# A change to a kernel

A Trainium2 kernel in raw Bass. Each change is traced through the code before it is run; then its result is given, and at the end why.

## The inputs

From the reference program:

~~~python
D_MODEL = 1024
BATCH = 1
SEQ = 512
DEPTH = 2
CHUNK = 64
D_PLE = 256
N_GROUPS = 4
GROUP_W = D_MODEL // N_GROUPS
HEAD_DIM = 64
N_HEADS_GROUP = GROUP_W // HEAD_DIM
D_FF = 2816
NORM_EPS = 1e-6
CONV_W = 4
LRU_C = 8.0
FOX_BLOCK = 128
RW_DECAY_RANK = 64
RW_A_RANK = 64
RW_GATE_RANK = 128
RW_IN_W = 3 * GROUP_W + RW_DECAY_RANK + RW_A_RANK + RW_GATE_RANK
RW_OFFSETS = (GROUP_W, 2 * GROUP_W, 3 * GROUP_W, 3 * GROUP_W + RW_DECAY_RANK,
              3 * GROUP_W + RW_DECAY_RANK + RW_A_RANK)
RW_GN_EPS = 64e-5
SW_WINDOW = 128
SW_WINDOW_CHUNKS = SW_WINDOW // CHUNK
SW_KV_HEADS = 2
KV_W = SW_KV_HEADS * HEAD_DIM
IN_WIDTHS = (GROUP_W, GROUP_W,
             GROUP_W, GROUP_W, GROUP_W, N_HEADS_GROUP,
             GROUP_W, GROUP_W, GROUP_W,
             RW_DECAY_RANK, RW_A_RANK, RW_GATE_RANK,
             GROUP_W, KV_W, KV_W)
D_IN = sum(IN_WIDTHS)
IN_OFFSETS = tuple(int(o) for o in np.cumsum(IN_WIDTHS)[:-1])
~~~

The reference program's inputs, by name, type and shape:

~~~text
x: float32 [1, 512, 1024]
p: float32 [2, 1, 512, 256]
ffn1_pre: float32 [2, 1024]
ffn1_post: float32 [2, 1024]
ffn1_wg: float32 [2, 1024, 2816]
ffn1_wu: float32 [2, 1024, 2816]
ffn1_wd: float32 [2, 2816, 1024]
mix_pre: float32 [2, 1024]
mix_post: float32 [2, 1024]
w_in: float32 [2, 1024, 2820]
lru_conv_w: float32 [2, 4, 256]
lru_conv_b: float32 [2, 256]
lru_wa: float32 [2, 4, 64, 64]
lru_ba: float32 [2, 256]
lru_wx: float32 [2, 4, 64, 64]
lru_bx: float32 [2, 256]
lru_lambda: float32 [2, 256]
fox_fb: float32 [2, 4]
rw_mu: float32 [2, 1024]
rw_w0: float32 [2, 256]
rw_w2: float32 [2, 64, 256]
rw_a0: float32 [2, 256]
rw_a2: float32 [2, 64, 256]
rw_g2: float32 [2, 128, 256]
rw_kk: float32 [2, 256]
rw_ka: float32 [2, 256]
rw_rk: float32 [2, 4, 64]
rw_ln_g: float32 [2, 256]
rw_ln_b: float32 [2, 256]
sw_sinks: float32 [2, 4]
grp_gain: float32 [2, 1024]
w_out: float32 [2, 1024, 1024]
ffn2_pre: float32 [2, 1024]
ffn2_post: float32 [2, 1024]
ffn2_wg: float32 [2, 1024, 2816]
ffn2_wu: float32 [2, 1024, 2816]
ffn2_wd: float32 [2, 2816, 1024]
pe_pre: float32 [2, 1024]
pe_wg: float32 [2, 1024, 1024]
pe_wp: float32 [2, 256, 1024]
pe_post: float32 [2, 1024]
~~~

## The kernel

This version passes the check below. Parts that the changes do not touch are left out, as marked.

~~~python
from contextlib import ExitStack
import numpy as np
import concourse.bass as bass
from concourse import mybir
F32 = mybir.dt.float32
F32R = mybir.dt.float32r
ALU = mybir.AluOpType
ACT = mybir.ActivationFunctionType
AX = mybir.AxisListType
P = 128
SEQ = 512
TB = SEQ // P
D = 1024
KD = D // P
DFF = 2816
KF = DFF // P
DEPTH = 2
GW = 256
NH = 4
HD = 64
DPLE = 256
UNIT = 2048
UP_STEPS = KF // 2
DOWN = KF // 2
FFN_UNITS = 2 * UP_STEPS + DOWN
MIX_UNITS = ["wag", "k", "r", "v", "lx", "lg", "fq", "fk", "fv", "sq", "skv"]
U_FFN1 = 0
# ... lines 28 to 35 stand in the diff
NEG = -1.0e30
CH = 64
# ... lines 38 to 52 left out
CST = {}
# ... lines 54 to 56 left out
    CST[_n] = _at
    _at += _w
NCST = _at
NCST_F32 = CST["mask4"]
N_FFN1, N_FFN1P, N_MIX, N_MIXP, N_FFN2, N_FFN2P, N_PE, N_PEP = range(8)
NORM_TILES = [KD] * 8
SQ_BASE = [sum(NORM_TILES[:n]) for n in range(len(NORM_TILES))]
Y_BASE = {N_FFN1P: 0, N_MIXP: 8, N_FFN2P: 16, N_PEP: 24}
# ... lines 65 to 78 stand in the diff
R_PREP = 4
DENSE = ["R"] * 7
# ... lines 81 to 88 left out
    pass
class Semaphores:
# ... lines 91 to 104 stand in the diff
     s.at_sc, s.at_max, s.at_es, s.at_exp, s.at_p, s.at_tr, s.at_pt, s.at_pv,
     s.at_y, s.z_mixed, s.rw_tanh, s.rw_lora, s.rw_gates, s.rw_cum, s.rw_E,
     s.rw_kkr, s.rw_sqk, s.rw_ss, s.rw_nrm, s.rw_ops, s.rw_bonus, s.rw_tr,
# ... lines 108 to 114 stand in the diff
def host_constants():
    c = np.zeros((P, NCST), np.float32)
# ... lines 117 to 137 left out
def build(nc, x_in, p_in, units, small, consts, out):
    ctx = ExitStack()
    with ctx:
        def sb(name, shape, dt=F32):
            return ctx.enter_context(nc.sbuf_tensor(name, shape, dt))
        x = sb("x", [P, KD, SEQ])
        raw = sb("raw", [P, 2, UNIT])
        whi = sb("whi", [P, 2, UNIT], F32R)
        wlo = sb("wlo", [P, 2, UNIT], F32R)
        scr = sb("scr", [P, 4, SEQ])
        sm = sb("sm", [P, NSMALL])
        cst = sb("cst", [P, NCST_F32])
        masks = sb("masks", [P, NCST - NCST_F32], mybir.dt.bfloat16)
        sd = sb("sd", [P, 4 * TB])
# ... lines 152 to 158 stand in the diff
            return nc.alloc_sbuf_tensor_at(name, [P] + shape, dt, offset=base + 4 * tile_offset)
        HALF, TOP = 16 * SEQ, 38 * SEQ + 16
        h_hi, h_lo = at("h_hi", 0, [KD, SEQ], F32R), at("h_lo", 8 * SEQ, [KD, SEQ], F32R)
        y_ffn = at("y_ffn", 0, [KD, SEQ])
# ... lines 163 to 170 stand in the diff
        fq = at("fq", o, [2, SEQ]); o += 1024
        fk = at("fk", o, [2, SEQ]); o += 1024
        fv = at("fv", o, [TB, GW]); o += 1024
# ... lines 174 to 180 left out
        kr = rt("kr", 0, [2, SEQ])
        e1, e3, e2, bg, kg, nrm, bon, gg = (rt(n, 2 + i) for i, n in enumerate(
# ... lines 183 to 186 left out
        gsd, ym = rt("gsd", 4), rt("ym", 7)
# ... lines 188 to 190 left out
        cb, prob, probT = rt("cb", 14, [2, SEQ]), rt("prob", 16, [3, SEQ]), rt("probT", 19, [2, SEQ])
        gsq = rt("gsq", 14, [6, SEQ])
        psum = ctx.enter_context(nc.psum_tensor("psum", [P, 8, SEQ], F32))
        s = make_semaphores(lambda name: ctx.enter_context(nc.semaphore(name)))
        b = Buffers()
        b.s, b.x, b.raw, b.whi, b.wlo, b.scr = s, x, raw, whi, wlo, scr
        b.psum, b.sm, b.cst, b.masks, b.sd = psum, sm, cst, masks, sd
        b.rinv, b.wf_hi, b.wf_lo, b.tiny, b.h_hi, b.h_lo = rinv, wf_hi, wf_lo, tiny, h_hi, h_lo
        b.y_ffn, b.act_hi, b.act_lo, b.y_mix, b.gate, b.p_raw = y_ffn, act_hi, act_lo, y_mix, gate, p_raw
        b.p_hi, b.p_lo, b.z, b.lx, b.lg, b.fq = p_hi, p_lo, z, lx, lg, fq
        b.fk, b.fv, b.sq, b.sk, b.sv, b.kr = fk, fv, sq, sk, sv, kr
        b.e1, b.e3, b.e2, b.bg, b.kg, b.nrm = e1, e3, e2, bg, kg, nrm
        b.bon, b.gg, b.tok, b.st, b.m1, b.av = bon, gg, tok, st, m1, av
        b.us, b.yr, b.vp, b.gsd, b.ym, b.am = us, yr, vp, gsd, ym, am
        b.tm, b.wm, b.xl, b.pm, b.xc, b.gr = tm, wm, xl, pm, xc, gr
        b.gi, b.la, b.lth, b.cb, b.prob, b.probT, b.gsq = gi, la, lth, cb, prob, probT, gsq
        load_input(nc, x_in, consts, b)
        with nc.Fori(0, DEPTH) as layer:
            run_layer(nc, layer, p_in, units, small, b)
            for sem in s.of_layer:
                nc.sync.sem_clear(sem)
# ... lines 212 to 268 stand in the diff
    z, lx, lg, fq, fk, fv, sq, sk, sv = b.z, b.lx, b.lg, b.fq, b.fk, b.fv, b.sq, b.sk, b.sv
    sm, cst, sd, rinv, tiny = b.sm, b.cst, b.sd, b.rinv, b.tiny
    V, A, T = nc.vector, nc.scalar, nc.tensor
    def vec(name, j=0, w=1):
        return sm[:, VEC[name] + j:VEC[name] + j + w]
# ... lines 274 to 279 left out
    ident, ones, bones = con("ident"), con("ones"), con("bones")
    eps, gn_eps, one = con("cols", 0, 1), con("cols", 1, 1), con("cols", 2, 1)
# ... lines 282 to 285 left out
    lam_t = [tiny[:, 4 + 2 * i:6 + 2 * i] for i in range(6)]
    f_y, f_e, f_l, ctok = (tiny[:, 16 + 16 * i:32 + 16 * i] for i in range(4))
    nsink, nmax, esink = tiny[:, 80:84], tiny[:, 84:88], tiny[:, 88:92]
# ... lines 289 to 294 stand in the diff
        sp.dma_start(sm[:, :], small[bass.ds(layer, 1)].rearrange("a p n -> (a p) n")).then_inc(s.small_in, 16)
        lu = units[bass.ds(layer, 1)].rearrange("a u p n -> (a u) p n")
        for j in range(2):
            sp.dma_start(raw[:, j, :], lu[j]).then_inc(s.raw0 if j == 0 else s.raw1, 16)
        with sp.Fori(0, NUNITS // 2 - 1) as i:
            for j in range(2):
                src = units[bass.ds(layer, 1), bass.ds(2 * i + (2 + j), 1)].rearrange("a u p n -> (a u p) n")
                sp.wait_ge(s.lo_done, 2 * i + (j + 1))
                sp.dma_start(raw[:, j, :], src).then_inc(s.raw0 if j == 0 else s.raw1, 16)
    def pool_program(pool):
        def lo(j, u):
            pool.wait_ge(s.hi_done, u + 1)
            nc.gpsimd.tensor_tensor(wlo[:, j, :], raw[:, j, :], whi[:, j, :], ALU.subtract).then_inc(s.lo_done, 1)
        with pool.Fori(0, NUNITS // 2) as i:
            for j in range(2):
                lo(j, 2 * i + j)
# ... lines 311 to 316 stand in the diff
        for t in range(TB):
            for t2 in range(t + 1):
                last = T.matmul(psum[:, 3, t * NH:(t + 1) * NH], con("tri") if t2 == t else ones,
                                f_l[:, t2 * NH:(t2 + 1) * NH], start=(t2 == 0), stop=(t2 == t))
        last.then_inc(s.c_mm, 1)
        yield
        pe.wait_ge(s.c_rdy, 1)
        for h in range(NH):
            spread(h, lambda t: ctok[:, t * NH + h:t * NH + h + 1].broadcast_to([P, P])).then_inc(s.cb_mm, 1)
        yield
        def scores(n):
            kind, h, i = n // 16, (n // 4) % 4, n % 4
# ... lines 329 to 344 left out
        def key_blocks(n):
            kind, i = n // 16, n % 4
# ... lines 347 to 356 left out
        def weigh(n):
            kind, h, i = n // 16, (n // 4) % 4, n % 4
# ... lines 359 to 380 left out
    def pe_rwkv(pe):
        for p in range(2):
            if p:
                pe.wait_ge(s.rw_done, 1)
# ... lines 385 to 388 left out
                     ).then_inc(s.rw_lora, 1)
            T.matmul(psum[:, 6, :], mat("g2", p * P, P), z[:, 1, 1:1 + SEQ], start=True, stop=True
# ... lines 391 to 398 stand in the diff
            if p == 0:
                pe.wait_ge(s.lru_gt, 2)
            for q, src in ((0, b.kr[:, 0, :]), (1, b.bg[:, :]), (3, z[:, 6 + p, 1:1 + SEQ]), (2, b.kg[:, :])):
# ... lines 402 to 411 left out
            for q in range(8):
                hh, t = q % 2, q // 2
# ... lines 414 to 450 left out
            for q in range(8):
                hh, t = q % 2, q // 2
# ... lines 453 to 455 left out
            for q in range(8):
                hh, t = q % 2, q // 2
# ... lines 458 to 496 left out
            last.then_inc(s.rw_y, 1)
            yield
            pe.wait_ge(s.rw_yE, p + 1)
# ... lines 500 to 506 stand in the diff
        for t in range(TB):
            last = T.matmul(psum[:, bank, col + t:col + t + 1], b.gsq[:, i % 6, t * P:(t + 1) * P], ones[:, 0:1],
                            start=(i in (0, 6) and t == 0), stop=(i in (5, 7) and t == TB - 1), skip_group_check=True)
        if i in (5, 7):
            last.then_inc(s.grp_mm, 1)
    def last_rstd(pe):
        pe.wait_ge(s.grp_r, 2)
        spread(6, lambda t: rinv[:, 12 + t:13 + t].broadcast_to([P, P])).then_inc(s.grp_rstd, 1)
# ... lines 515 to 525 left out
    def pe_program(pe):
        def blk(slot, n):
            return whi[:, slot, n * P:(n + 1) * P], wlo[:, slot, n * P:(n + 1) * P]
        def mm3(dst, w, a_hi, a_lo, start, stop):
            T.matmul(dst, w[0], a_hi, start=start, stop=False)
            T.matmul(dst, w[0], a_lo, start=False, stop=False)
            return T.matmul(dst, w[1], a_hi, start=False, stop=stop)
        def mm3t(dst, a_hi, a_lo, w_hi, w_lo, start, stop):
            T.matmul(dst, a_hi, w_hi, start=start, stop=False)
            T.matmul(dst, a_hi, w_lo, start=False, stop=False)
            return T.matmul(dst, a_lo, w_hi, start=False, stop=stop)
        def stat(n, k, bank):
            i = SQ_BASE[n] + k
            pe.wait_ge(s.sq_ready, i + 1)
            if k == 0 and n:
                pe.wait_ge(s.norm_sd, n)
            for t in range(TB):
                last = T.matmul(psum[:, bank, t:t + 1], scr[:, i % 4, t * P:(t + 1) * P], ones[:, 0:1],
                                start=(k == 0 and t == 0), stop=(k == NORM_TILES[n] - 1 and t == TB - 1),
                                skip_group_check=True)
            last.then_inc(s.stat_mm, 1)
        def rstd(n, bank):
            pe.wait_ge(s.norm_r, n + 1)
            if n:
                pe.wait_ge(s.rstd_used, n)
            spread(bank, lambda t: rinv[:, t:t + 1].broadcast_to([P, P])).then_inc(s.norm_rstd, 1)
        def norm(n, sbank=7, rbank=6):
            for k in range(NORM_TILES[n]):
                stat(n, k, sbank)
            rstd(n, rbank)
# ... lines 556 to 569 stand in the diff
            def gate_unit(tiles_wait):
                for k in range(KD):
# ... lines 572 to 576 left out
                last.then_inc(s.unit_done, 1)
# ... lines 578 to 637 left out
        def unit_ready(u):
            pe.wait_ge(s.lo_done, u + 1)
# ... lines 640 to 643 left out
        for m, name in enumerate(MIX_UNITS):
            u = U_MIX + m
            bank = 2 * (m % 2)
# ... lines 647 to 667 left out
            last.then_inc(s.unit_done, 1)
            if m == 4 or m == 5 or m == 7 or m == 8:
                next(rwkv)
            if m == 6 or m == 9:
# ... lines 672 to 676 left out
                    pe.wait_ge(s.rw_tok, 4)
                for g, w in enumerate(("bda", "bdx")):
# ... lines 679 to 690 stand in the diff
            next(turns[turn])
# ... lines 692 to 694 left out
        for m in range(4):
            u = U_OUT + m
            unit_ready(u)
            if m >= 2:
                pe.wait_ge(s.y_evac, Y_BASE[N_MIXP] + 2 * (m - 1))
            project(u, 2 * (m % 2)).then_inc(s.unit_done, 1)
# ... lines 701 to 730 stand in the diff
            act.wait_ge(s.at_max, n + 1)
            w = (i + 1) * P if kind == 0 else min(i + 1, 2) * P
            c = n % 4
            if kind == 1:
                A.activation(esink[:, c:c + 1], vec("sink", h), ACT.Exp, bias=nmax[:, c:c + 1]).then_inc(s.at_es, 1)
            A.activation(b.prob[:, n % 3, 0:w], b.prob[:, n % 3, 0:w], ACT.Exp, bias=nmax[:, c:c + 1],
                         accum_out=rsum[:, n:n + 1]).then_inc(s.at_exp, 1)
        def turned(n):
            kind, i = n // 16, n % 4
# ... lines 740 to 755 left out
    def act_rwkv(act):
        for p in range(2):
            act.wait_ge(s.rw_kkr, p + 1)
            A.activation(scr[:, 0, :], b.kr[:, 0, :], ACT.Square).then_inc(s.rw_sqk, 1)
            act.wait_ge(s.rw_lora, 3 * p + 1)
            A.activation(b.e3[:, :], psum[:, 4, :], ACT.Sigmoid, bias=vec("w0", p)).then_inc(s.rw_gates, 1)
            act.wait_ge(s.rw_lora, 3 * p + 2)
            A.activation(b.bg[:, :], psum[:, 5, :], ACT.Sigmoid, bias=vec("a0", p)).then_inc(s.rw_gates, 1)
            act.wait_ge(s.rw_lora, 3 * p + 3)
            A.activation(b.gg[:, :], psum[:, 6, :], ACT.Copy).then_inc(s.rw_gates, 1)
            yield
            act.wait_ge(s.rw_cum, p + 1)
            A.activation(b.e2[:, :], b.e1[:, :], ACT.Exp, scale=DECAY).then_inc(s.rw_E, 1)
# ... lines 769 to 775 stand in the diff
                act.wait_ge(s.rw_tr, 4 * p + n + 1)
                A.activation(b.tok[:, q, :, :].rearrange("p t n -> p (t n)"), psum[:, 4 + q, :], ACT.Copy
# ... lines 778 to 781 left out
            for l in range(1, 6):
                for half in range(2):
                    act.wait_ge(s.rw_P, 2 * (5 * p + l - 1) + half + 1)
                    A.activation(b.pm[:, 4 * half:4 * half + 4, :].rearrange("p q n -> p (q n)"),
                                 psum[:, 4 + 2 * half, :], ACT.Copy).then_inc(s.rw_Pe, 1)
# ... lines 787 to 790 left out
            A.activation(b.m1[:, :], psum[:, 5, :], ACT.Copy).then_inc(s.rw_m1E, 1)
            yield
            act.wait_ge(s.rw_vp, p + 1)
            A.activation(b.vp[:, :, :].rearrange("p q n -> p (q n)"), psum[:, 6, :], ACT.Copy).then_inc(s.rw_vpE, 1)
# ... lines 795 to 797 left out
            act.wait_ge(s.rw_y, p + 1)
            A.activation(b.yr[:, :], psum[:, 7, :], ACT.Copy).then_inc(s.rw_yE, 1)
            yield
            act.wait_ge(s.rw_ym, p + 1)
# ... lines 802 to 808 stand in the diff
        act.wait_ge(s.lru_y, 2)
        for i, k in enumerate(SPLIT_ORDER[:6]):
            A.activation(b.gsq[:, i, :], YG[k // 2](k % 2), ACT.Square).then_inc(s.grp_sq, 1)
        yield
        act.wait_ge(s.grp_mm, 1)
        A.activation(sd[:, 0:12], psum[:, 3, 0:12], ACT.Sqrt, bias=eps, scale=1.0 / GW).then_inc(s.grp_sd, 1)
        yield
        yield
        act.wait_ge(s.rw_y, 2)
# ... lines 818 to 823 left out
    def act_program(act):
        steps = [0]
        def link(ins):
            steps[0] += 1
            ins.then_inc(s.act_step, 1)
            act.wait_ge(s.act_step, steps[0])
# ... lines 830 to 834 left out
        def hi_u(u):
            if u < NUNITS:
                hi(u % 2, 16 * (u // 2 + 1), u - 1 if u >= 2 else None)
        def square(n, k, src):
            i = SQ_BASE[n] + k
            if i >= 4:
                act.wait_ge(s.stat_mm, i - 3)
            A.activation(scr[:, i % 4, :], src, ACT.Square).then_inc(s.sq_ready, 1)
        def root(n, bank, width):
            act.wait_ge(s.stat_mm, SQ_BASE[n] + NORM_TILES[n])
            if n:
                act.wait_ge(s.norm_r, n)
            A.activation(sd[:, 0:TB], psum[:, bank, 0:TB], ACT.Sqrt, bias=eps, scale=1.0 / width).then_inc(s.norm_sd, 1)
        def h_part(n_apply, k):
            act.wait_ge(s.h_f, n_apply + 1)
            A.activation(h_hi[:, k, :], scr[:, n_apply % 4, :], ACT.Copy).then_inc(s.h_hi_rdy, 1)
        def norm_of_x(n, upd, apply0):
# ... lines 852 to 857 stand in the diff
                hi_u(0)
            for k in range(KD):
                h_part(apply0 + k, k)
            if n == N_FFN1:
                hi_u(1)
        def ffn(f):
            u0 = ubase(f)
            n_post = (N_FFN1P, N_FFN2P)[f]
            with act.Fori(0, UP_STEPS) as i:
                act.wait_ge(s.unit_done, 2 * i + (u0 + 1))
                act.wait_ge(s.act_f, i + (UP_STEPS * f + 1))
                A.activation(scr[:, 0:2, :], psum[:, 0:2, :], ACT.Silu).then_inc(s.silu_done, 1)
                hi(u0 % 2, 16 * i + 16 * ((u0 + 2) // 2 + 1), None)
                act.wait_ge(s.act_f, i + (UP_STEPS * f + 2))
                A.activation(act_hi[:, bass.ds(2 * i, 2), :], scr[:, 2:4, :], ACT.Copy).then_inc(s.act_hi_rdy, 1)
# ... lines 873 to 882 stand in the diff
                A.activation(y_ffn[:, d, :], psum[:, d, :], ACT.Copy,
                             scale=vec(("ffn1_post", "ffn2_post")[f], d)).then_inc(s.y_evac, 1)
            hi_u(d0 + DOWN + 1)
            root(n_post, 0, D)
        act.sem_inc(s.silu_done, 1)
        def lru_gates(j):
            for g, (dst, bias) in enumerate(((b.gr, "ba"), (b.gi, "bx"))):
# ... lines 890 to 892 left out
                A.activation(dst[:, :], psum[:, 4 + g, :], ACT.Sigmoid, bias=vec(bias, j)).then_inc(s.lru_gt, 1)
# ... lines 894 to 908 left out
        A.activation(lam_t[1], lam_t[0], ACT.Exp, scale=-1.0).then_inc(s.lam_e, 1)
# ... lines 910 to 912 left out
        for m, name in enumerate(MIX_UNITS):
            u = U_MIX + m
            act.wait_ge(s.unit_done, u + 1)
            bank = 2 * (m % 2)
# ... lines 917 to 946 left out
        link(A.activation(f_e, f_e, ACT.Exp, scale=-1.0))
        A.activation(f_e, f_e, ACT.Ln, bias=one).then_inc(s.f_ln, 1)
# ... lines 949 to 958 left out
        for m in range(4):
            u = U_OUT + m
            act.wait_ge(s.unit_done, u + 1)
            for j in range(2):
                d = 2 * m + j
                bank = 2 * (m % 2) + j
                square(N_MIXP, d, psum[:, bank, :])
                A.activation(y_mix[:, d, :], psum[:, bank, :], ACT.Copy, scale=vec("mix_post", d)).then_inc(s.y_evac, 1)
            hi_u(u + 2)
# ... lines 968 to 990 stand in the diff
        dve.wait_ge(s.c_rdy, 1)
        yield
        yield
        def top(n):
            kind, h, i = n // 16, (n // 4) % 4, n % 4
# ... lines 996 to 1013 left out
        def share(n):
            kind, h, i = n // 16, (n // 4) % 4, n % 4
# ... lines 1016 to 1032 left out
    def dve_rwkv(dve, link):
        for p in range(2):
            k_, r_, v_ = (z[:, 2 * m + p, 1:1 + SEQ] for m in (1, 2, 3))
            V.tensor_scalar(b.kr[:, 0, :], k_, vec("kk", p), None, ALU.mult).then_inc(s.rw_kkr, 1)
# ... lines 1037 to 1040 left out
            V.tensor_tensor(b.e3[:, :], b.e1[:, :], b.e3[:, :], ALU.subtract).then_inc(s.rw_cum, 1)
            dve.wait_ge(s.rw_gates, 3 * p + 2)
            link(V.tensor_scalar(b.kg[:, :], b.bg[:, :], vec("ka", p), kam1[:, p:p + 1], ALU.mult, ALU.add))
            link(V.tensor_tensor(b.kg[:, :], b.kg[:, :], k_, ALU.mult))
# ... lines 1045 to 1054 stand in the diff
            link(V.tensor_tensor(b.kg[:, :], b.kg[:, :], b.e2[:, :], ALU.mult))
            link(V.scalar_tensor_tensor(b.kr[:, 0, :], b.kr[:, 0, :], -1.0, b.e3[:, :], ALU.mult, ALU.mult))
            V.tensor_tensor(b.kr[:, 1, :], r_, b.e1[:, :], ALU.mult).then_inc(s.rw_ops, 1)
            yield
            dve.wait_ge(s.rw_bonus, p + 1)
            V.tensor_tensor(b.bon[:, :], psum[:, 6, :], v_, ALU.mult).then_inc(s.rw_bon, 1)
            yield
            yield
            if p == 0:
                dve.wait_ge(s.f_mm, 1)
# ... lines 1065 to 1104 left out
            for cc in range(NCH):
# ... lines 1106 to 1110 left out
                if cc < NCH - 1:
                    dve.wait_ge(s.rw_x, 7 * p + cc + 1)
                    dve.wait_ge(s.rw_s, 8 * p + cc + 1)
                    link(V.tensor_tensor(b.st[:, cc + 1, :], psum[:, 5, 0:HD], b.st[:, cc, :], ALU.add))
                    last = (cc + 1) * CH - 1
                    V.tensor_scalar(b.st[:, cc + 1, :], b.st[:, cc + 1, :], b.e1[:, last:last + 1], None, ALU.mult
                                    ).then_inc(s.rw_s, 1)
                    yield
            yield
            dve.wait_ge(s.rw_mean, p + 1)
            V.scalar_tensor_tensor(b.ym[:, :], psum[:, 4, :], -1.0 / HD, b.yr[:, :], ALU.mult, ALU.add
# ... lines 1122 to 1130 stand in the diff
            V.tensor_tensor(r_, b.ym[:, :], b.gg[:, :], ALU.mult).then_inc(s.rw_done, 1)
            dve.wait_ge(s.rw_done, p + 1)
            yield
    def group_lo(dve, i, k):
        dve.wait_ge(s.h_hi_rdy, 16 + i + 1)
        V.tensor_tensor(h_lo[:, k, :], YG[k // 2](k % 2), h_hi[:, k, :], ALU.subtract).then_inc(s.h_rdy, 1)
    def dve_groups(dve):
        yield
        dve.wait_ge(s.grp_sd, 1)
        V.reciprocal(rinv[:, 0:12], sd[:, 0:12]).then_inc(s.grp_r, 1)
# ... lines 1141 to 1149 left out
    def dve_program(dve):
        steps = [0]
        def link(ins):
            steps[0] += 1
            ins.then_inc(s.dve_step, 1)
            dve.wait_ge(s.dve_step, steps[0])
# ... lines 1156 to 1160 left out
        def apply(n, tiles, bank, apply0, gain):
            dve.wait_ge(s.norm_rstd, n + 1)
            cnt = len(tiles)
            for k in range(cnt + 1):
                if k < cnt:
                    src, g, _ = tiles[k]
# ... lines 1167 to 1178 left out
        def residual(n, y, bank, half, upd):
            dve.wait_ge(s.y_evac, Y_BASE[n] + KD)
            dve.wait_ge(s.norm_rstd, n + 1)
            for k in range(KD + 1):
                if k < KD:
                    V.scalar_tensor_tensor(y[:, k, :], y[:, k, :], 0.5 if half else 1.0, psum[:, bank, :],
                                           ALU.mult, ALU.mult).then_inc(s.dve_step, 1)
                if k >= 1:
                    dve.wait_ge(s.dve_step, steps[0] + k)
                    if k == KD:
                        dve.sem_inc(s.rstd_used, 1)
                    V.tensor_tensor(x[:, k - 1, :], x[:, k - 1, :], y[:, k - 1, :], ALU.add).then_inc(s.x_upd, 1)
            steps[0] += KD
            dve.wait_ge(s.x_upd, upd * KD)
# ... lines 1193 to 1277 left out
        next(rwkv)
        convolve(1)
# ... lines 1280 to 1285 stand in the diff
        turns = {"R": rwkv, "T": dve_attention(dve, link), "G": dve_groups(dve)}
        for turn in MERGE:
            next(turns[turn])
        dve.wait_ge(s.grp_sd, 2)
        V.reciprocal(rinv[:, 12:16], sd[:, 12:16]).then_inc(s.grp_r, 1)
# ... lines 1291 to 1296 left out
        invert(N_MIXP)
        residual(N_MIXP, y_mix, 6, False, 2)
# ... lines 1299 to 1317 stand in the diff
            sp_program(sp)
        @block.gpsimd
        def _(pool):
            pool_program(pool)
        @block.tensor
        def _(pe):
            pe_program(pe)
        @block.scalar
        def _(act):
            act_program(act)
        @block.vector
        def _(dve):
            dve_program(dve)
def kernel(**inputs):
# ... lines 1332 to 1348 left out
    for l in range(DEPTH):
        w_in = a["w_in"][l]
        todo = list(ffn_units(a["ffn1_wg"][l], a["ffn1_wu"][l], a["ffn1_wd"][l]))
        for name in MIX_UNITS:
            if name == "sq":
                w = w_in[:, 2308:2564].reshape(D, NH, HD)[:, [0, 2, 1, 3]].reshape(D, GW)
                todo.append(cols(w, 0))
            else:
# ... lines 1357 to 1364 stand in the diff
            v = _np.asarray(v).reshape(-1, P).T
            small[l, :, VEC[name]:VEC[name] + v.shape[1]] = v
# ... lines 1367 to 1380 left out
        for h in range(NH):
            r, c = HD * (h % 2), P * (h // 2) + HD * (h % 2)
            small[l, r:r + HD, SM["bda"] + c:SM["bda"] + c + HD] = a["lru_wa"][l, h]
            small[l, r:r + HD, SM["bdx"] + c:SM["bdx"] + c + HD] = a["lru_wx"][l, h]
        small[l, 0:64, SM["wa2"]:SM["wa2"] + GW] = a["rw_w2"][l]
        small[l, 64:128, SM["wa2"]:SM["wa2"] + GW] = a["rw_a2"][l]
# ... lines 1387 to 1398 stand in the diff
~~~

## The check

Each version is built for the chip and then run in the instruction-level simulator with its race detector on. The run must end, and the outputs must be finite and agree with the reference within bounds. A version can fail by a data race, a semaphore race, a deadlock, NaN or inf, wrong values, a read of memory that it has not written, or a refusal by the build. The simulator fills memory that was never written with NaN and refuses most reads of bytes that still belong to an earlier tile.

## Change 1, to the kernel above

~~~diff
--- before.py
+++ after.py
@@ -28,8 +28,9 @@
 U_MIX = FFN_UNITS
 U_OUT = U_MIX + len(MIX_UNITS)
 U_FFN2 = U_OUT + 4
-U_PE = U_FFN2 + FFN_UNITS
-NUNITS = U_PE + 5
+U_WP = U_FFN2 + FFN_UNITS
+U_WG = U_WP + 1
+NUNITS = U_WG + 4
 EPS = 1e-6
 GN_EPS = 64e-5
 DECAY = float(np.exp(-0.5))
@@ -65,14 +66,14 @@
 LAYER_SEMS = ["small_in", "raw0", "raw1", "hi_done", "lo_done", "unit_done", "sq_ready", "stat_mm", "norm_sd",
         "norm_r", "norm_rstd", "rstd_used", "h_f", "h_hi_rdy", "h_rdy", "x_upd", "silu_done",
         "act_f", "act_hi_rdy", "act_rdy", "down_d", "y_evac", "dve_step", "act_step", "tile_evac",
-        "wf_rdy", "f_mm", "f_y", "f_ln", "f_lf", "c_mm", "c_rdy", "cb_mm", "cb_rdy",
+        "wf_rdy", "f_mm", "f_t", "f_tr", "f_y", "f_ln", "f_lf", "c_mm", "c_rdy", "cb_mm", "cb_rdy",
         "lam_e", "lam_sp", "lru_xc", "lru_mm", "lru_gt", "lru_a", "lru_t", "lru_s", "lru_poly", "lru_th",
         "lru_y", "at_s", "at_sc", "at_max", "at_es", "at_exp", "at_p", "at_tr", "at_pt", "at_pv",
         "at_y", "z_mixed", "rw_tanh", "rw_lora", "rw_gates", "rw_cum", "rw_E", "rw_kkr", "rw_sqk", "rw_ss",
         "rw_nrm", "rw_ops", "rw_bonus", "rw_tr", "rw_tok", "rw_bon", "rw_A", "rw_am", "rw_xl", "rw_P",
         "rw_Pe", "rw_TP", "rw_updw", "rw_updt", "rw_av", "rw_avE", "rw_m1", "rw_m1E", "rw_vp", "rw_vpE", "rw_u",
-        "rw_usb", "rw_x", "rw_s", "rw_y", "rw_yE", "rw_mean", "rw_ym", "rw_ysq", "rw_var", "rw_sd",
-        "rw_done", "p_in", "p_tr", "p_hi", "p_rdy", "pt_mm", "gate_rdy", "grp_sq", "grp_mm", "grp_sd", "grp_r",
+        "rw_usb", "rw_x", "rw_s", "rw_y", "rw_yE", "rw_mean", "rw_ym", "rw_ysq", "rw_var", "rw_sd", "rw_kn", "rw_knb", "rw_gs", "rw_gsb",
+        "rw_done", "p_in", "p_hi", "p_rdy", "pt_mm", "gate_rdy", "grp_sq", "grp_mm", "grp_sd", "grp_r",
         "grp_rstd"]
 ATT_UNITS = 2 * NH * TB
 ATT_TICKS = 2 + ATT_UNITS + 4
@@ -91,14 +92,13 @@
     pass
 def make_semaphores(make):
     s = Semaphores()
-    s.in_cst, s.in_masks, s.in_tr = make("in_cst"), make("in_masks"), make("in_tr")
-    s.out_tr, s.out_f, s.out_dma = make("out_tr"), make("out_f"), make("out_dma")
-    s.in_x = [make(f"in_x{t}") for t in range(TB)]
+    s.in_cst, s.in_masks, s.out_dma = make("in_cst"), make("in_masks"), make("out_dma")
+    s.in_x = [make(f"in_x{n}") for n in range(KD // 2)]
     s.of_layer = [make(name) for name in LAYER_SEMS]
     (s.small_in, s.raw0, s.raw1, s.hi_done, s.lo_done, s.unit_done, s.sq_ready,
      s.stat_mm, s.norm_sd, s.norm_r, s.norm_rstd, s.rstd_used, s.h_f,
      s.h_hi_rdy, s.h_rdy, s.x_upd, s.silu_done, s.act_f, s.act_hi_rdy, s.act_rdy,
-     s.down_d, s.y_evac, s.dve_step, s.act_step, s.tile_evac, s.wf_rdy, s.f_mm,
+     s.down_d, s.y_evac, s.dve_step, s.act_step, s.tile_evac, s.wf_rdy, s.f_mm, s.f_t, s.f_tr,
      s.f_y, s.f_ln, s.f_lf, s.c_mm, s.c_rdy, s.cb_mm,
      s.cb_rdy, s.lam_e, s.lam_sp, s.lru_xc, s.lru_mm, s.lru_gt, s.lru_a,
      s.lru_t, s.lru_s, s.lru_poly, s.lru_th, s.lru_y, s.at_s,
@@ -108,7 +108,8 @@
      s.rw_tok, s.rw_bon, s.rw_A, s.rw_am, s.rw_xl, s.rw_P, s.rw_Pe, s.rw_TP,
      s.rw_updw, s.rw_updt, s.rw_av, s.rw_avE, s.rw_m1, s.rw_m1E, s.rw_vp,
      s.rw_vpE, s.rw_u, s.rw_usb, s.rw_x, s.rw_s, s.rw_y, s.rw_yE, s.rw_mean,
-     s.rw_ym, s.rw_ysq, s.rw_var, s.rw_sd, s.rw_done, s.p_in, s.p_tr,
+     s.rw_ym, s.rw_ysq, s.rw_var, s.rw_sd, s.rw_kn, s.rw_knb, s.rw_gs, s.rw_gsb,
+     s.rw_done, s.p_in,
      s.p_hi, s.p_rdy, s.pt_mm, s.gate_rdy, s.grp_sq, s.grp_mm, s.grp_sd, s.grp_r,
      s.grp_rstd) = s.of_layer
     return s
@@ -152,7 +153,7 @@
         rinv = sb("rinv", [P, 4 * TB])
         wf_hi = sb("wf_hi", [P, KD * NH], F32R)
         wf_lo = sb("wf_lo", [P, KD * NH], F32R)
-        tiny = sb("tiny", [P, 160])
+        tiny = sb("tiny", [P, 176])
         base = nc.sbuf_base
         sb("arena", [P, 60 * SEQ])
         def at(name, tile_offset, shape, dt=F32):
@@ -163,8 +164,8 @@
         act_hi = at("act_hi_t", HALF, [KF, SEQ], F32R)
         act_lo = at("act_lo_t", HALF + KF * SEQ, [KF, SEQ], F32R)
         y_mix, gate = at("y_mix", HALF, [KD, SEQ]), at("gate", HALF + 8 * SEQ, [KD, SEQ])
-        p_raw = at("p_raw", TOP, [TB, DPLE])
-        p_hi, p_lo = at("p_hi", TOP + 1024, [2, SEQ], F32R), at("p_lo", TOP + 2048, [2, SEQ], F32R)
+        p_raw = at("p_raw", 8 * SEQ, [2, SEQ])
+        p_hi, p_lo = at("p_hi", 10 * SEQ, [2, SEQ], F32R), at("p_lo", 12 * SEQ, [2, SEQ], F32R)
         o = HALF
         z = at("z", o, [8, SEQ + 1]); o += 8 * (SEQ + 1)
         lg = at("lg", o, [2, SEQ]); o += 1024
@@ -212,57 +213,27 @@
             nc.all_engine_barrier()
         store_output(nc, out, b)
 def load_input(nc, x_in, consts, b):
-    s, x, cst, scr, raw, psum = b.s, b.x, b.cst, b.scr, b.raw, b.psum
-    ident = cst[:, CST["ident"]:CST["ident"] + P]
-    xt = raw[:, :, :].rearrange("p a n -> p (a n)").rearrange("p (t d) -> p t d", t=TB)
+    s, scr = b.s, b.scr
     with nc.Block() as block:
         @block.sync
         def _(sp):
-            sp.dma_start(cst[:, :], consts[:, 0:NCST_F32]).then_inc(s.in_cst, 16)
             sp.dma_start(scr[:, :, :].rearrange("p a n -> p (a n)")[:, 0:NCST - NCST_F32], consts[:, NCST_F32:NCST]
                          ).then_inc(s.in_masks, 16)
-            for t in range(TB):
-                sp.dma_start(xt[:, t, :], x_in[t * P:(t + 1) * P, :]).then_inc(s.in_x[t], 16)
-        @block.tensor
-        def _(pe):
-            pe.wait_ge(s.in_cst, 16)
-            for k in range(KD):
-                for t in range(TB):
-                    if k == 0:
-                        pe.wait_ge(s.in_x[t], 16)
-                    last = nc.tensor.transpose(psum[:, k, t * P:(t + 1) * P], xt[:, t, k * P:(k + 1) * P], ident)
-                last.then_inc(s.in_tr, 1)
+            sp.dma_start(b.cst[:, :], consts[:, 0:NCST_F32]).then_inc(s.in_cst, 16)
+            for n in range(KD // 2):
+                sp.dma_start(b.x[:, 2 * n:2 * n + 2, :], x_in[:, 2 * n:2 * n + 2, :]).then_inc(s.in_x[n], 16)
         @block.vector
         def _(dve):
             dve.wait_ge(s.in_masks, 16)
             nc.vector.tensor_copy(b.masks[:, :], scr[:, :, :].rearrange("p a n -> p (a n)")[:, 0:NCST - NCST_F32])
-            for k in range(KD):
-                dve.wait_ge(s.in_tr, k + 1)
-                nc.vector.tensor_copy(x[:, k, :], psum[:, k, :])
 def store_output(nc, out, b):
-    s, x, cst, raw, psum = b.s, b.x, b.cst, b.raw, b.psum
-    ident = cst[:, CST["ident"]:CST["ident"] + P]
-    xt = raw[:, :, :].rearrange("p a n -> p (a n)").rearrange("p (t d) -> p t d", t=TB)
+    s = b.s
     with nc.Block() as block:
-        @block.tensor
-        def _(pe):
-            for t in range(TB):
-                for k in range(KD):
-                    last = nc.tensor.transpose(psum[:, 2 * t + k // 4, (k % 4) * P:(k % 4 + 1) * P],
-                                               x[:, k, t * P:(t + 1) * P], ident)
-                last.then_inc(s.out_tr, 1)
-        @block.vector
-        def _(dve):
-            for t in range(TB):
-                dve.wait_ge(s.out_tr, t + 1)
-                nc.vector.tensor_copy(xt[:, t, :].rearrange("p (a n) -> p a n", a=2),
-                                      psum[:, 2 * t:2 * t + 2, :]).then_inc(s.out_f, 1)
         @block.sync
         def _(sp):
-            for t in range(TB):
-                sp.wait_ge(s.out_f, t + 1)
-                sp.dma_start(out[t * P:(t + 1) * P, :], xt[:, t, :]).then_inc(s.out_dma, 16)
-            sp.wait_ge(s.out_dma, 16 * TB)
+            for n in range(KD // 2):
+                sp.dma_start(out[:, 2 * n:2 * n + 2, :], b.x[:, 2 * n:2 * n + 2, :]).then_inc(s.out_dma, 16)
+            sp.wait_ge(s.out_dma, 16 * (KD // 2))
 def run_layer(nc, layer, p_in, units, small, b):
     s, x, raw, whi, wlo, scr, psum = b.s, b.x, b.raw, b.whi, b.wlo, b.scr, b.psum
     h_hi, h_lo, y_ffn, y_mix, gate, act_hi, act_lo = b.h_hi, b.h_lo, b.y_ffn, b.y_mix, b.gate, b.act_hi, b.act_lo
@@ -289,6 +260,7 @@
     kam1 = tiny[:, 92:94]
     rsum = tiny[:, 96:128]
     rinv_a = tiny[:, 128:160]
+    knorm, gnorm = tiny[:, 160:168], tiny[:, 168:176]
     def ubase(stage):
         return {0: U_FFN1, 1: U_FFN2}[stage]
     def sp_program(sp):
@@ -311,6 +283,17 @@
     def spread(bank, column):
         for t in range(TB):
             last = T.matmul(psum[:, bank, t * P:(t + 1) * P], column(t), ident, start=True, stop=True)
+        return last
+    def spread_heads(bank, values):
+        for hh in range(2):
+            for t in range(TB):
+                last = T.matmul(psum[hh * HD:(hh + 1) * HD, bank, t * P:(t + 1) * P],
+                                values[:, 2 * t + hh:2 * t + hh + 1].broadcast_to([P, HD]), ident, start=True, stop=True)
+        return last
+    def head_sums(bank, src):
+        for t in range(TB):
+            last = T.matmul(psum[:, bank, 2 * t:2 * t + 2], src[:, t * P:(t + 1) * P], bones[:, 0:P:HD],
+                            start=True, stop=True)
         return last
     def pe_attention(pe):
         pe.wait_ge(s.f_lf, 1)
@@ -391,8 +374,10 @@
                      ).then_inc(s.rw_lora, 1)
             yield
             pe.wait_ge(s.rw_sqk, p + 1)
-            T.matmul(psum[:, 7, :], bones, scr[:, 0, :], start=True, stop=True).then_inc(s.rw_ss, 1)
-            yield
+            head_sums(7, scr[:, 0, :]).then_inc(s.rw_ss, 1)
+            yield
+            pe.wait_ge(s.rw_kn, p + 1)
+            spread_heads(7, knorm).then_inc(s.rw_knb, 1)
             pe.wait_ge(s.rw_ops, p + 1)
             T.matmul(psum[:, 6, :], bones, scr[:, 1, :], start=True, stop=True).then_inc(s.rw_bonus, 1)
             yield
@@ -500,7 +485,9 @@
             T.matmul(psum[:, 4, :], bones, b.yr[:, :], start=True, stop=True).then_inc(s.rw_mean, 1)
             yield
             pe.wait_ge(s.rw_ysq, p + 1)
-            T.matmul(psum[:, 5, :], bones, scr[:, 0, :], start=True, stop=True).then_inc(s.rw_var, 1)
+            head_sums(5, scr[:, 0, :]).then_inc(s.rw_var, 1)
+            pe.wait_ge(s.rw_gs, p + 1)
+            spread_heads(4, gnorm).then_inc(s.rw_gsb, 1)
             yield
     def group_sum(pe, bank, col, j, i):
         pe.wait_ge(s.grp_sq, i + 1)
@@ -556,14 +543,14 @@
         def project(u, bank, done_last=True):
             order = SPLIT_ORDER if U_OUT <= u < U_OUT + 4 else range(KD)
             for n, k in enumerate(order):
-                if u in (U_MIX, U_OUT, U_PE):
+                if u in (U_MIX, U_OUT, U_WG):
                     pe.wait_ge(s.h_rdy, h_count(u, n))
                 for j in range(2):
                     last = mm3(psum[:, bank + j, :], blk(u % 2, 2 * k + j), h_hi[:, k, :], h_lo[:, k, :],
                                n == 0, n == KD - 1)
             return last
         def h_count(u, k):
-            return {U_FFN1: 0, U_MIX: 8, U_OUT: 16, U_FFN2: 24, U_PE: 32}[u] + k + 1
+            return {U_FFN1: 0, U_MIX: 8, U_OUT: 16, U_FFN2: 24, U_WG: 32}[u] + k + 1
         def ffn(f):
             u0 = ubase(f)
             n_post = (N_FFN1P, N_FFN2P)[f]
@@ -679,12 +666,14 @@
                     T.matmul(psum[:, 4 + g, :], mat(w, j * P, P), b.xc[:, :], start=True, stop=True
                              ).then_inc(s.lru_mm, 1)
         pe.wait_ge(s.wf_rdy, 2)
+        for k in range(KD):
+            last = mm3(psum[0:NH, 7, :], (b.wf_hi[:, k * NH:(k + 1) * NH], b.wf_lo[:, k * NH:(k + 1) * NH]),
+                       h_hi[:, k, :], h_lo[:, k, :], k == 0, k == KD - 1)
+        last.then_inc(s.f_mm, 1)
+        pe.wait_ge(s.f_t, 1)
         for t in range(TB):
-            for k in range(KD):
-                c = slice(t * P, (t + 1) * P)
-                last = mm3t(psum[:, 7, t * NH:(t + 1) * NH], h_hi[:, k, c], h_lo[:, k, c],
-                            b.wf_hi[:, k * NH:(k + 1) * NH], b.wf_lo[:, k * NH:(k + 1) * NH], k == 0, k == KD - 1)
-        last.then_inc(s.f_mm, 1)
+            last = T.transpose(psum[:, 7, t * NH:(t + 1) * NH], b.probT[0:NH, 0, t * P:(t + 1) * P], ident[0:NH, 0:NH])
+        last.then_inc(s.f_tr, 1)
         pe.wait_ge(s.tile_evac, 2 * len(MIX_UNITS))
         turns = {"R": rwkv, "T": pe_attention(pe), "G": pe_groups(pe)}
         for turn in MERGE:
@@ -701,30 +690,35 @@
         norm(N_MIXP)
         norm(N_FFN2)
         ffn(1)
-        norm(N_PE)
-        pe.wait_ge(s.p_in, 16)
-        for j in range(2):
-            for t in range(TB):
-                last = T.transpose(psum[:, 4 + j, t * P:(t + 1) * P], b.p_raw[:, t, j * P:(j + 1) * P], ident)
-            last.then_inc(s.p_tr, 1)
+        unit_ready(U_WP)
+        pe.wait_ge(s.p_rdy, 1)
+        pe.wait_ge(s.y_evac, Y_BASE[N_FFN2P] + KD)
+        for d in range(KD + 2):
+            if d < KD:
+                if d >= 4:
+                    pe.wait_ge(s.y_evac, Y_BASE[N_PEP] + d - 3)
+                for k in range(2):
+                    last = mm3(psum[:, 2 + d % 4, :], blk(U_WP % 2, k * KD + d), b.p_hi[:, k, :], b.p_lo[:, k, :],
+                               k == 0, k == 1)
+                last.then_inc(s.pt_mm, 1)
+            if d == KD:
+                pe.wait_ge(s.pt_mm, KD)
+                pe.sem_inc(s.unit_done, 1)
+            if d >= 2:
+                stat(N_PE, d - 2, 7)
+        rstd(N_PE, 6)
+        pe.wait_ge(s.y_evac, Y_BASE[N_PEP] + KD)
         for m in range(4):
-            u = U_PE + m
+            u = U_WG + m
             unit_ready(u)
             if m >= 2:
                 pe.wait_ge(s.gate_rdy, 2 * (m - 1))
             project(u, 2 * (m % 2)).then_inc(s.unit_done, 1)
-        unit_ready(U_PE + 4)
-        pe.wait_ge(s.p_rdy, 2)
-        for d in range(KD):
-            if d < 4:
-                pe.wait_ge(s.gate_rdy, 4 + d + 1)
-            else:
-                pe.wait_ge(s.y_evac, Y_BASE[N_PEP] + d - 3)
-            for k in range(2):
-                last = mm3(psum[:, d % 4, :], blk((U_PE + 4) % 2, k * KD + d), b.p_hi[:, k, :], b.p_lo[:, k, :],
-                           k == 0, k == 1)
-            last.then_inc(s.pt_mm, 1)
-        norm(N_PEP)
+            if m == 1:
+                for k in range(KD):
+                    stat(N_PEP, k, 7)
+            if m == 2:
+                rstd(N_PEP, 6)
     def act_attention(act):
         def exps(n):
             kind, h, i = n // 16, (n // 4) % 4, n % 4
@@ -769,7 +763,7 @@
             A.activation(b.e3[:, :], b.e3[:, :], ACT.Exp, scale=-DECAY).then_inc(s.rw_E, 1)
             A.activation(b.e1[:, :], b.e1[:, :], ACT.Exp, scale=-DECAY).then_inc(s.rw_E, 1)
             act.wait_ge(s.rw_ss, p + 1)
-            A.activation(b.nrm[:, :], psum[:, 7, :], ACT.Sqrt).then_inc(s.rw_nrm, 1)
+            A.activation(knorm, psum[:, 7, 0:8], ACT.Sqrt).then_inc(s.rw_nrm, 1)
             yield
             yield
             for n, q in enumerate((0, 1, 3, 2)):
@@ -802,7 +796,7 @@
             A.activation(scr[:, 0, :], b.ym[:, :], ACT.Square).then_inc(s.rw_ysq, 1)
             yield
             act.wait_ge(s.rw_var, p + 1)
-            A.activation(b.gsd[:, :], psum[:, 5, :], ACT.Sqrt, bias=gn_eps, scale=1.0 / HD).then_inc(s.rw_sd, 1)
+            A.activation(gnorm, psum[:, 5, 0:8], ACT.Sqrt, bias=gn_eps, scale=1.0 / HD).then_inc(s.rw_sd, 1)
             yield
     def act_groups(act):
         act.wait_ge(s.at_y, 4)
@@ -852,6 +846,8 @@
             for k in range(KD):
                 if upd:
                     act.wait_ge(s.x_upd, KD * (upd - 1) + k + 1)
+                elif k % 2 == 0:
+                    act.wait_ge(s.in_x[k // 2], 16)
                 square(n, k, x[:, k, :])
             root(n, 7, D)
             if n == N_FFN1:
@@ -873,10 +869,16 @@
                 act.wait_ge(s.unit_done, 2 * i + (u0 + 2))
                 hi((u0 + 1) % 2, 16 * i + 16 * ((u0 + 3) // 2 + 1), None)
             d0 = u0 + 2 * UP_STEPS
+            if f == 1:
+                act.dma_start(b.p_raw[:, :, :], p_in[bass.ds(layer, 1)].rearrange("a p t n -> (a p) t n")
+                              ).then_inc(s.p_in, 16)
             with act.Fori(0, 5) as i:
                 for j in range(2):
                     act.wait_ge(s.unit_done, 2 * i + (d0 + j + 1))
                     hi((d0 + j) % 2, 16 * i + 16 * ((d0 + 2 + j) // 2 + 1), None)
+            if f == 1:
+                act.wait_ge(s.p_in, 16)
+                A.activation(b.p_hi[:, :, :], b.p_raw[:, :, :], ACT.Copy).then_inc(s.p_hi, 1)
             for d in range(KD):
                 act.wait_ge(s.down_d, KD * f + d + 1)
                 square(n_post, d, psum[:, d, :])
@@ -968,23 +970,29 @@
         root(N_MIXP, 7, D)
         norm_of_x(N_FFN2, 2, 24)
         ffn(1)
-        act.dma_start(b.p_raw[:, :, :], p_in[bass.ds(layer, 1)].rearrange("a (t p) d -> p (a t) d", p=P)
-                      ).then_inc(s.p_in, 16)
-        norm_of_x(N_PE, 3, 32)
-        for j in range(2):
-            act.wait_ge(s.p_tr, j + 1)
-            A.activation(b.p_hi[:, j, :], psum[:, 4 + j, :], ACT.Copy).then_inc(s.p_hi, 1)
+        for d in range(KD + 2):
+            if d < KD:
+                act.wait_ge(s.pt_mm, d + 1)
+                A.activation(y_mix[:, d, :], psum[:, 2 + d % 4, :], ACT.Copy).then_inc(s.y_evac, 1)
+            if d >= 2:
+                act.wait_ge(s.x_upd, 2 * KD + d - 1)
+                square(N_PE, d - 2, x[:, d - 2, :])
+        root(N_PE, 7, D)
+        for k in range(KD):
+            h_part(32 + k, k)
+        hi_u(U_WP + 2)
         for m in range(4):
-            u = U_PE + m
+            u = U_WG + m
             act.wait_ge(s.unit_done, u + 1)
+            if m < 2:
+                for k in range(4 * m, 4 * m + 4):
+                    act.wait_ge(s.y_evac, Y_BASE[N_PEP] + k + 1)
+                    square(N_PEP, k, y_mix[:, k, :])
             for j in range(2):
                 A.activation(gate[:, 2 * m + j, :], psum[:, 2 * (m % 2) + j, :], ACT.Sigmoid).then_inc(s.gate_rdy, 1)
             hi_u(u + 2)
-        for d in range(KD):
-            act.wait_ge(s.pt_mm, d + 1)
-            square(N_PEP, d, psum[:, d % 4, :])
-            A.activation(y_mix[:, d, :], psum[:, d % 4, :], ACT.Copy, scale=vec("pe_post", d)).then_inc(s.y_evac, 1)
-        root(N_PEP, 7, D)
+            if m == 1:
+                root(N_PEP, 7, D)
     def dve_attention(dve, link):
         dve.wait_ge(s.c_mm, 1)
         V.tensor_copy(ctok, psum[:, 3, 0:16]).then_inc(s.c_rdy, 1)
@@ -1045,10 +1053,10 @@
             link(V.scalar_tensor_tensor(scr[:, 1, :], r_, vec("rk", p), b.kg[:, :], ALU.mult, ALU.mult))
             yield
             dve.wait_ge(s.rw_nrm, p + 1)
-            link(V.tensor_scalar(b.nrm[:, :], b.nrm[:, :], 1e-12, None, ALU.max))
-            link(V.reciprocal(b.nrm[:, :], b.nrm[:, :]))
-            dve.wait_ge(s.rw_sqk, p + 1)
-            link(V.tensor_tensor(b.kr[:, 0, :], b.kr[:, 0, :], b.nrm[:, :], ALU.mult))
+            link(V.tensor_scalar(knorm, knorm, 1e-12, None, ALU.max))
+            V.reciprocal(knorm, knorm).then_inc(s.rw_kn, 1)
+            dve.wait_ge(s.rw_knb, p + 1)
+            link(V.tensor_tensor(b.kr[:, 0, :], b.kr[:, 0, :], psum[:, 7, :], ALU.mult))
             link(V.tensor_tensor(b.bg[:, :], b.kr[:, 0, :], b.bg[:, :], ALU.mult))
             dve.wait_ge(s.rw_E, 3 * (p + 1))
             link(V.tensor_tensor(b.bg[:, :], b.bg[:, :], b.e2[:, :], ALU.mult))
@@ -1122,9 +1130,10 @@
                                    ).then_inc(s.rw_ym, 1)
             yield
             dve.wait_ge(s.rw_sd, p + 1)
-            link(V.reciprocal(b.gsd[:, :], b.gsd[:, :]))
+            V.reciprocal(gnorm, gnorm).then_inc(s.rw_gs, 1)
             dve.wait_ge(s.rw_ym, p + 1)
-            link(V.tensor_tensor(b.ym[:, :], b.ym[:, :], b.gsd[:, :], ALU.mult))
+            dve.wait_ge(s.rw_gsb, p + 1)
+            link(V.tensor_tensor(b.ym[:, :], b.ym[:, :], psum[:, 4, :], ALU.mult))
             link(V.tensor_scalar(b.ym[:, :], b.ym[:, :], vec("ln_g", p), vec("ln_b", p), ALU.mult, ALU.add))
             dve.wait_ge(s.rw_bon, p + 1)
             link(V.tensor_tensor(b.ym[:, :], b.ym[:, :], b.bon[:, :], ALU.add))
@@ -1280,6 +1289,8 @@
         lru_product(1)
         lru_output(1)
         dve.wait_ge(s.f_mm, 1)
+        V.tensor_copy(b.probT[0:NH, 0, :], psum[0:NH, 7, :]).then_inc(s.f_t, 1)
+        dve.wait_ge(s.f_tr, 1)
         V.tensor_tensor(f_y, psum[:, 7, 0:16], vec("fb", 0, 16), ALU.add).then_inc(s.f_y, 1)
         dve.wait_ge(s.f_ln, 1)
         V.scalar_tensor_tensor(f_l, f_y, 0.0, f_e, ALU.min, ALU.subtract).then_inc(s.f_lf, 1)
@@ -1299,19 +1310,26 @@
         invert(N_FFN2)
         apply_x(N_FFN2, 24, "ffn2_pre")
         ffn(1)
+        dve.wait_ge(s.p_hi, 1)
+        V.tensor_tensor(b.p_lo[:, :, :], b.p_raw[:, :, :], b.p_hi[:, :, :], ALU.subtract).then_inc(s.p_rdy, 1)
         invert(N_FFN2P)
         residual(N_FFN2P, y_ffn, 1, True, 3)
         invert(N_PE)
         apply_x(N_PE, 32, "pe_pre")
-        for j in range(2):
-            dve.wait_ge(s.p_hi, j + 1)
-            V.tensor_tensor(b.p_lo[:, j, :], psum[:, 4 + j, :], b.p_hi[:, j, :], ALU.subtract).then_inc(s.p_rdy, 1)
-        for d in range(KD):
-            dve.wait_ge(s.y_evac, Y_BASE[N_PEP] + d + 1)
-            dve.wait_ge(s.gate_rdy, KD)
-            link(V.tensor_tensor(y_mix[:, d, :], y_mix[:, d, :], gate[:, d, :], ALU.mult))
         invert(N_PEP)
-        residual(N_PEP, y_mix, 6, False, 4)
+        dve.wait_ge(s.norm_rstd, N_PEP + 1)
+        for k in range(KD):
+            V.scalar_tensor_tensor(y_mix[:, k, :], y_mix[:, k, :], vec("pe_post", k), psum[:, 6, :], ALU.mult, ALU.mult
+                                   ).then_inc(s.dve_step, 1)
+        steps[0] += KD
+        dve.wait_ge(s.dve_step, steps[0])
+        for k in range(KD + 1):
+            if k < KD:
+                dve.wait_ge(s.gate_rdy, k + 1)
+                V.tensor_tensor(y_mix[:, k, :], y_mix[:, k, :], gate[:, k, :], ALU.mult).then_inc(s.dve_step, 1)
+            if k >= 1:
+                dve.wait_ge(s.dve_step, steps[0] + k)
+                V.tensor_tensor(x[:, k - 1, :], x[:, k - 1, :], y_mix[:, k - 1, :], ALU.add).then_inc(s.x_upd, 1)
     with nc.Block() as block:
         @block.sync
         def _(sp):
@@ -1357,8 +1375,8 @@
                 todo.append(cols(w_in, off[name]))
         todo += [cols(a["w_out"][l], m * GW) for m in range(4)]
         todo += list(ffn_units(a["ffn2_wg"][l], a["ffn2_wu"][l], a["ffn2_wd"][l]))
+        todo.append(a["pe_wp"][l].reshape(2, P, D).transpose(1, 0, 2).reshape(P, UNIT))
         todo += [cols(a["pe_wg"][l], m * GW) for m in range(4)]
-        todo.append(a["pe_wp"][l].reshape(2, P, D).transpose(1, 0, 2).reshape(P, UNIT))
         for u, t in enumerate(todo):
             units[l, u] = t
         def put(name, v):
@@ -1387,12 +1405,15 @@
         small[l, :, SM["g2"]:SM["g2"] + GW] = a["rw_g2"][l]
         small[l, :, SM["wf"]:SM["wf"] + 32] = cols(w_in, 1280, NH)
     nc = _bacc.Bacc("TRN2", target_bir_lowering=False, num_devices=1)
-    arrays = {"x_in": _np.ascontiguousarray(a["x"].reshape(SEQ, D)),
-              "p_in": _np.ascontiguousarray(a["p"].reshape(DEPTH, SEQ, DPLE)),
+    def feature_major(v, tiles):
+        v = v.reshape(-1, SEQ, tiles, P).transpose(0, 3, 2, 1)
+        return _np.ascontiguousarray(v)
+    arrays = {"x_in": feature_major(a["x"], KD)[0], "p_in": feature_major(a["p"], DPLE // P),
               "units_in": units, "small_in_t": small, "consts_in": host_constants()}
     args = [nc.dram_tensor(n, v.shape, _mybir.dt.from_np(v.dtype), kind="ExternalInput").ap()
             for n, v in arrays.items()]
-    args.append(nc.dram_tensor("out_0", (SEQ, D), F32, kind="ExternalOutput").ap())
+    args.append(nc.dram_tensor("out_0", (P, KD, SEQ), F32, kind="ExternalOutput").ap())
     build(nc, *args)
     r = _run(nc, [arrays], core_ids=[0])
-    return r.results[0]["out_0"].reshape(1, SEQ, D)
+    out = r.results[0]["out_0"].reshape(P, KD, SEQ)
+    return _np.ascontiguousarray(out.transpose(2, 1, 0)).reshape(1, SEQ, D)
~~~

### Trace

1. The diff, in order.
- Unit indices: `U_WP` precedes `U_WG`, `NUNITS = U_WG + 4`.
- Semaphores: adds f_t, f_tr, rw_kn, rw_knb, rw_gs, rw_gsb. Drops p_tr, in_tr, out_tr, out_f. `in_x` is one per pair of tiles.
- `tiny` grows to 176 columns. `p_raw`, `p_hi`, `p_lo` move to tile offsets 8, 10 and 12.
- `load_input` and `store_output` become plain DMAs, with no PE block.
- `spread_heads` and `head_sums` serve rwkv: banks 7, 5, 4 and knorm/gnorm.
- Forget gate: one [4, 512] product in bank 7, a DVE copy to `probT`, four transposes.
- Tail: pt products in banks 2..5 run before the gate units. N_PE and N_PEP stats go to bank 7, rstd to bank 6.
- ACT and DVE follow. The host emits feature-major x, p and out, and swaps the pe units.

2. Unit numbers. FFN_UNITS = 33, so U_FFN2 = 48, U_WP = 81, U_WG = 82, NUNITS = 86, the same total as before. `act.Fori(0, 5)` prepares up to d0+11 = 81, and `hi_u(d0 + DOWN + 1)` prepares 82. `hi_u(U_WP + 2)` prepares 83 and waits unit_done 82. PE raises 82 by `pe.sem_inc(s.unit_done, 1)`. A sequencer increment can fire before a matmul completes, but `pe.wait_ge(s.pt_mm, KD)` stands in front of it and is met by completions. Slot 1 is free then. The host appends wp before wg, matching.

3. p buffers. h_lo is tiles 8..15, so p_raw 8..9, p_hi 10..11 and p_lo 12..13 lie inside it. Is h_lo still being read? The ACT DMA follows the up loop's last wait, i=10: unit_done u0+22, so every up unit has completed. y_ffn occupies 0..7. The next h_lo write is DVE's apply for N_PE, behind norm_rstd 7, which PE issues after all eight pt products; matmuls complete in order. p_hi follows `act.wait_ge(s.p_in, 16)`, p_lo follows p_hi, and PE waits `p_rdy`. Disjoint in time.

4. pt loop.
- PE first waits y_evac 24, so banks 0..7 of the down product are evacuated. At d=0 bank 2 is written and pt_mm reaches 1; ACT evacuates, y_evac 25.
- At d=2 ACT evacuates, then waits x_upd 17, the first update of the third residual. PE at d=2 posts pt_mm 3 before its stat wait, so ACT can proceed.
- At d=4 PE waits y_evac 25 and reuses bank 2. At d=7 it waits 28 and reuses bank 5, last filled at d=3.
- At d=9 the last N_PE stat needs sq_ready 56. ACT supplies it after x_upd 24.
No cycle.

5. N_PEP.
- ACT at m=0 waits unit_done 83 and squares k=0..3 into scr 0..3. Those scr tiles were last read for h_lo, which h_rdy 40 covers, since PE waited for it in unit 82.
- At m=1, k=4 is index 60 and waits stat_mm 57. PE begins those stats after its m=1 project, which ACT has already seen as unit_done 84. The k=0 stat waits norm_sd 7, given by root(N_PE).
- At m=2 PE waits gate_rdy 2, projects, then `rstd(N_PEP, 6)` waits norm_r 8. ACT's root comes after its m=1 gates, and DVE's invert follows it.
- rstd_used 7 comes from the N_PE apply. Bank 6 is free.
Order is complete.

6. DVE tail. Gain times y_mix times bank 6, `wait_ge(s.dve_step, steps[0])`, then gates with gate_rdy k+1, then the add. The old final x_upd wait is gone. Is sem_clear then unordered with the last x_upd increment, or the store DMA with the last x write? The old load's DVE copies into x carried no semaphore and were read in the following Block, so compute completion rests on the Block boundary there too. The boundary's implementation is not printed, so this stays a small risk. `out_dma` reaches 64 and is waited.

7. Head sums. bones[:, 0:P:HD] picks columns 0 and 64, so output column 2t+hh is right. Each start clears bits, not data, so the eight columns survive. spread_heads gives v[n] on 64 partitions from start 0 or 64, and values[:, 2t+hh] matches. Bank 7: ACT's read leads through rw_nrm and rw_kn to the spread. DVE's read precedes rw_ops, which PE waits for before moving on. Bank 4: gs follows DVE's mean subtraction on DVE, and rw_done guards p=1. The gs wait shares a PE turn with var, matching the ACT and DVE turns.

8. New DVE wait `rw_knb`. PE supplies it in the turn after rw_ss. For p=0 PE turns are at m=4, 5, 7, 8, so the third is m=7. If DVE reaches its nrm segment one turn earlier, PE's work between turns (the lru product at m=6) must not need later DVE work. DVE's placement of `next(rwkv)` and `convolve(0)`, and MERGE, are left out. This remains open and carries no finding.

9. Forget gate. Output [4, 512] in bank 7. `f_t` covers DVE's copy before the transposes overwrite bank 7. The in_ [4, 128] against ident[0:4, 0:4] gives [128, 4] at columns 4t. DVE adds after f_tr. Whether `probT` tile 19 is still live for lru is decided in omitted lines.

10. Load. x tiles: four DMAs with one semaphore each. ACT waits `s.in_x[k // 2]` for k even, and all later x readers descend from ACT's squares. Masks: DVE waits in_masks. cst: `sp.dma_start(b.cst[:, :], ...).then_inc(s.in_cst, 16)`. The old and only printed waiter was `pe.wait_ge(s.in_cst, 16)` in the removed PE block, and the diff adds none. Unlike compute, this DMA is not finished by an engine's program ending: the store still waits explicitly on out_dma.

11. Who reads cst first? PE's stat for N_FFN1, k=0, reads `ones[:, 0:1]` after sq_ready 1, which follows in_x[0] = 16. Next ACT's root reads `eps` and spread reads `ident`. Does in_x[0] imply cst has landed, since cst was issued earlier on the same SP queue? The Trainium skill's DMA page says completion is not FIFO per issuing engine and that only the DMA's own full semaphore count shows its data landed. Its sow note orders writes of one SDMA engine across its queues, and both DMAs start from 128 partitions, so all 16 engines might carry each. That would make the bytes likely present, but the page names the first DMA's semaphore as the ordering an author has. A detector working by semaphores sees a DMA write of cst and a PE read with no edge.

12. Weighing. The tail, the p buffers and the head sums close. The fault printed in full is cst: written by DMA and read by PE and ACT with its only visible wait removed. It is met at the first norm of layer 0. Its uncertainty is whether same-queue order is credited. Second is the possible cycle through rw_knb, undecidable here. The forecast is a data race on cst.

Verdict before the run: it fails with a data race (chance of passing: 40 in 100).

### Result

The version deadlocked.

~~~text
DeadlockException: Deadlock detected!
simulate(): machine quiescent with 8 timeline(s) still parked — deadlock:
  Core 0: PE waits for DVE, DVE waits for PE.
  The program has branches, so an instruction said to be still to come may never run.
  Core 0: PE is stuck at I-2232 (EventSemaphore, just before kernel.py:338): at_p (Sem159) is 20 and must be >= 21. DVE I-5294 (TensorScalarPtr, kernel.py:1029) adds 1 on each pass of its loop, and DVE is stuck in that loop at I-5575; 31 more instructions would add to it.
  Core 0: DVE is stuck at I-5575 (TensorTensor, kernel.py:1059): rw_knb (Sem205) is 1 and must be >= 2. PE I-1317 (Matmult, kernel.py:290) adds 1 on each pass of its loop, and PE is stuck in that loop at I-2232; 1 more instruction would add to it.
  Core 0: SP is stuck at I-6282 (FusedRegOps, just before kernel.py:275): lo_done (Sem111) is 46 and must be >= 47. PL I-204 (TensorTensor, kernel.py:279) adds 1 on each pass of its loop, and PL is stuck in that loop at I-204; 1 more instruction would add to it.
  Core 0: ACT is stuck at I-4456 (EventSemaphore, just before kernel.py:738): at_tr (Sem160) is 20 and must be >= 21. PE I-1896 (Matmult, kernel.py:338) adds 1 on each pass of its loop, and PE is stuck in that loop at I-2232; 31 more instructions would add to it.
  Core 0: PL is stuck at I-204 (TensorTensor, kernel.py:279): hi_done (Sem110) is 46 and must be >= 47. ACT I-4011 (Activation, kernel.py:828) adds 1 on each pass of its loop, and ACT is stuck in that loop at I-4456; 29 m
~~~

## Trying a fix

DVE is stuck at `rw_knb` 1, needing 2, so this is the p = 1 pass. PE, which would add it, waits at `at_p` 20 for 21, which DVE must add. In `dve_rwkv` the turn that waits for `rw_nrm` now also waits for `rw_knb`. In `pe_rwkv` the change put `spread_heads` after the `yield` that follows `head_sums`, one turn later. In `MERGE` attention turns likely lie between those two. ACT, SP and PL are held up behind; PL's line is cut. One repair is to supply `rw_knb` in PE's own second turn when p = 1. For p = 0 the value 1 was reached with the late placement, and the layout there is left out, so that placement stays. The norm pair `rw_gs`, `rw_gsb` already shares one turn.

~~~diff
--- before.py
+++ after.py
@@ -376,7 +376,10 @@
             pe.wait_ge(s.rw_sqk, p + 1)
             head_sums(7, scr[:, 0, :]).then_inc(s.rw_ss, 1)
-            yield
+            if p == 0:
+                yield
             pe.wait_ge(s.rw_kn, p + 1)
             spread_heads(7, knorm).then_inc(s.rw_knb, 1)
+            if p == 1:
+                yield
             pe.wait_ge(s.rw_ops, p + 1)
             T.matmul(psum[:, 6, :], bones, scr[:, 1, :], start=True, stop=True).then_inc(s.rw_bonus, 1)
~~~

For p = 1 the chain `rw_ss`, `rw_nrm`, `rw_kn`, `rw_knb` now runs inside the second turn of PE, ACT and DVE, so no attention turn stands inside it. The count of yields stays the same, and bank 7 was already held across that gap. What remains is what the deadlock may have hidden: the missing `in_cst` wait, or the last `x` writes before `store_output` and the clear of `x_upd`. Those keep the chance moderate. Chance of passing: 72 in 100.

The patched version passed the check.

The run confirms that posting `rw_knb` in PE's second turn for p = 1 cures the cycle; the patched version was not run on a chip. The try guessed the order in `MERGE`, which is left out, and the pass agrees with it. In that turn PE now waits for ACT's root and DVE's reciprocal before later attention work. The check raised nothing against the `cst` load or the last `x` writes.

## Why change 1 failed

The rule, from the code and confirmed by the run: a turn of one engine may not wait for what its partner issues a turn later, if the work that the partner must finish first needs, directly or through another engine, a post that stands behind the blocked wait. Each engine's program is in order, so a blocked turn also blocks the posts behind it. Here that work was an attention turn that needed `at_p` from DVE.

Before the change `nrm` went from ACT straight to DVE, and all that DVE's second turn waited for was posted in turns no later than its own. A chip would hang too: the hang page of the Trainium skill counts unsatisfiable semaphore waits among causes of a hang.

The trace in hindsight. Step 8 found the right wait but stopped short. It examined only p = 0 and left the matter open on unprinted placements. The printed generators were enough to make it the leading suspicion for p = 1: PE has a `yield` between `rw_ss` and its wait for `rw_kn`, DVE has none between its waits for `rw_nrm` and `rw_knb`, and `MERGE` draws both R and T turns from `turns`, though its order is not printed. Step 7 had made this turn comparison for `rw_gs` but not for `rw_kn`.

Step 11 chose a race on `cst` instead. The patched version has the same load, with no printed wait on `in_cst`, and the check did not object. Step 11 named the strongly ordered increment but gave it too little weight: the increment lands after every earlier write of its DMA engine. With 128 partitions on both sides, both DMAs likely use all 16 engines, so a full `in_x[0]` would cover the earlier `cst` data. Step 12 ranked the two the wrong way round.

To carry over. When a change adds a round trip between engines whose programs are interleaved generators, number the yields on both sides and look, for every pass, for a turn that waits for a post the partner makes only in a later turn. Where there is one, check that nothing the partner does before that post needs what the waiting engine posts after its wait. The late placement for p = 0 did not deadlock.
